# A change to a kernel

A Trainium2 kernel in raw Bass. Each change is traced through the code before it is run; then its result is given, and at the end why.

## The inputs

From the reference program:

~~~python
D_MODEL = 1024
BATCH = 1
SEQ = 512
DEPTH = 2
DEC_BATCH = 8
DEC_SEQ = 16
PAST_LEN = 256
CHUNK = 64
D_CONV = 512
N_CONV_HEADS = 8
CONV_WIDTH = 3
D_POOL = 512
POOL_WINDOWS = (2, 4, 8, 16)
N_POOL_GROUPS = len(POOL_WINDOWS)
POOL_GROUP = D_POOL // N_POOL_GROUPS
POOL_STATE = max(POOL_WINDOWS) - 1
D_MIX = D_CONV + D_POOL
D_IN = 3 * D_CONV + D_POOL
D_FF = 2816
N_MEM = 256
N_XHEADS = 4
XHEAD_DIM = D_MODEL // N_XHEADS
EPS = 1e-6
kernel_name = "hybrid_conv_pool_streaming_encoder_step"
_drawn_inputs = setup_inputs
def setup_inputs(seed: int = 0) -> dict:
    key = jax.random.key(seed)
    ks = jax.random.split(key, 24)
    nrm = lambda k, shape, s: jax.random.normal(k, shape, jnp.float32) * s
    return {
        "x_prompt": nrm(ks[0], (BATCH, SEQ, D_MODEL), 1.0),
        "x_sample": nrm(ks[1], (DEC_BATCH, DEC_SEQ, D_MODEL), 1.0),
        "mem_prompt": nrm(ks[2], (BATCH, N_MEM, D_MODEL), 1.0),
        "cache_mem_k": nrm(ks[3], (DEPTH, DEC_BATCH, N_MEM, N_XHEADS, XHEAD_DIM), 1.0),
        "cache_mem_v": nrm(ks[4], (DEPTH, DEC_BATCH, N_MEM, N_XHEADS, XHEAD_DIM), 1.0),
        "state_conv": nrm(ks[5], (DEPTH, DEC_BATCH, CONV_WIDTH - 1, D_CONV), 1.0),
        "state_pool": nrm(ks[6], (DEPTH, DEC_BATCH, POOL_STATE, D_POOL), 1.0),
        "ffn_norm": 1.0 + nrm(ks[7], (DEPTH, 2, D_MODEL), 0.05),
        "ffn_w_in": nrm(ks[8], (DEPTH, 2, D_MODEL, 2 * D_FF), D_MODEL ** -0.5),
        "ffn_w_out": nrm(ks[9], (DEPTH, 2, D_FF, D_MODEL), D_FF ** -0.5),
        "mix_norm": 1.0 + nrm(ks[10], (DEPTH, D_MODEL), 0.05),
        "mix_w_in": nrm(ks[11], (DEPTH, D_MODEL, D_IN), D_MODEL ** -0.5),
        "conv_w": nrm(ks[12], (DEPTH, CONV_WIDTH, D_CONV), CONV_WIDTH ** -0.5),
        "pool_w": nrm(ks[13], (DEPTH, N_POOL_GROUPS, POOL_GROUP, POOL_GROUP), POOL_GROUP ** -0.5),
        "pool_scale": 1.0 + nrm(ks[14], (DEPTH, D_POOL), 0.05),
        "mix_w_out": nrm(ks[15], (DEPTH, D_MIX, D_MODEL), D_MIX ** -0.5),
        "xattn_norm": 1.0 + nrm(ks[16], (DEPTH, D_MODEL), 0.05),
        "mem_norm": 1.0 + nrm(ks[17], (DEPTH, D_MODEL), 0.05),
        "xattn_wq": nrm(ks[18], (DEPTH, D_MODEL, D_MODEL), D_MODEL ** -0.5),
        "xattn_wkv": nrm(ks[19], (DEPTH, D_MODEL, 2 * D_MODEL), D_MODEL ** -0.5),
        "xattn_wo": nrm(ks[20], (DEPTH, D_MODEL, D_MODEL), D_MODEL ** -0.5),
        "final_norm": 1.0 + nrm(ks[21], (D_MODEL,), 0.05),
    }
def setup_inputs(seed=0):
    import zlib
    import numpy as np
    out = dict(_drawn_inputs(seed))
    spreads = {}
    factors = {'xattn_norm': 8.0}
    for name, (base, spread) in spreads.items():
        noise = np.random.default_rng([zlib.crc32(name.encode()), seed]).standard_normal(out[name].shape)
        drawn = base * np.exp(spread * noise) if base else spread * noise
        out[name] = __import__('jax').numpy.asarray(drawn.astype(out[name].dtype))
    for name, factor in factors.items():
        out[name] = (out[name] * factor).astype(out[name].dtype)
    return out
~~~

## The kernel

This version passes the check below. Parts that the changes do not touch are left out, as marked.

~~~python
import concourse.bass as bass
from concourse import mybir
from contextlib import ExitStack
D = 1024
P = 128
DEPTH = 2
TP, NB, TD = 512, 8, 16
T = TP + NB * TD
HT = T // 2
DC = 512
DFF = 2816
NMEM = 256
# ... lines 13 to 16 left out
KC = D // P
# ... lines 18 to 21 left out
G_FFN, G_NEXT, G_MIX, G_ATT, G_MEM, G_PSCALE, G_CONV = (0, 8), 16, 24, 32, 40, 48, 52
N_FFN = 25
# ... lines 24 to 28 left out
N_MIX = 34
# ... lines 30 to 33 left out
N_ATT = 41
I_FFN = (0, N_FFN + N_MIX + N_ATT)
# ... lines 36 to 49 left out
STEPS = 7
# ... lines 51 to 56 left out
F_B11, F_B21, F_N1, F_B22, F_N2, F_T3, F_T4 = range(7)
# ... lines 58 to 60 left out
def weights_at(h):
    r, strassen = h % H_LAYER, None
    swapped = H_KV <= r < H_WO
    for f in (H_FFN0, H_FFN1):
        if f <= r < f + RING_FFN:
# ... lines 66 to 70 left out
            strassen = r % STEPS if r < n else None
# ... lines 72 to 79 left out
class Counts:
    def __init__(self, eng, sems, settled, settles=False):
        self.settled = settled
        self.eng, self.sems, self.n, self.last, self.settles = eng, sems, {}, None, settles
    def value(self, name, more=0):
        return self.n.get(name, 0) + more
    def take(self, name, n=1):
        self.n[name] = self.n.get(name, 0) + n
        self.eng.wait_ge(self.sems[name], self.value(name))
        if self.settles:
            self.settle()
    def settle(self):
        self.eng.sem_inc(self.settled, 1)
    def note(self, name, n=1):
        self.n[name] = self.n.get(name, 0) + n
    def did(self, name):
        self.note(name)
        self.last = name
    def own(self):
        if self.last:
            self.eng.wait_ge(self.sems[self.last], self.value(self.last))
def program(nc, x_prompt, x_sample, mem_prompt, cache_k, cache_v, state_conv, state_pool, ffn_norm,
# ... lines 102 to 108 left out
    with ctx:
        def sb(name, shape, dt=f32):
            return ctx.enter_context(nc.sbuf_tensor(name, shape, dt))
        xT = sb("xT", [P, KC, T])
        XF = sb("XF", [P, 17920], f32r)
        low = nc.sbuf_base
# ... lines 115 to 118 left out
        F = nc.alloc_sbuf_tensor_at("F", [P, 11392], f32, offset=low - 7680 * 4)
        Mf, mrow3, stage = F[:, 2048:9088], F[:, 9088:10624], F[:, 10624:11392]
# ... lines 121 to 126 stand in the diff
        memT = sb("memT", [P, KC, NMEM])
        sqsum = sb("sqsum", [P, T])
        rstd = sb("rstd", [P, T])
        ident = sb("ident", [P, P])
        onesd = sb("onesd", [P, P])
# ... lines 132 to 139 left out
        tmp = [Mf[:, i * T:(i + 1) * T] for i in range(4)]
        gate, val = tmp[0:2], tmp[2:4]
        sq = [Mf[:, 5632 + i * T:5632 + (i + 1) * T] for i in range(2)]
# ... lines 143 to 148 stand in the diff
        p_ext = [Mf[:, 2580 + i * 776:2580 + i * 776 + PX] for i in range(2)]
        u_ext = [Mf[:, 4132 + i * UX:4132 + (i + 1) * UX] for i in range(2)]
# ... lines 151 to 166 left out
        names = """prod_ready m_copied psum_read sum_made gate_f32 diff_made b12_made q_made t4_made
            x_loaded0 x_loaded1 x_loaded2 x_loaded3 x_loaded4 x_copied mem_copied counts_made mem_loaded rows_loaded misc_loaded consts raw_full0 raw_full1 w_hi w_ready item_ready
            item_done mem_sq mem_ms mem_rstd xn_hi x_sq xn_ready sq_added norm_log rstd_ready gate_silu hid_f32
            hid_hi hid_ready par_ready pw_hi pw_ready part_hi memx_ready exp_done prob_ready nmax_ready nmax_dec mem_scaled settled_sp settled_pool settled_act settled_dve settled_pe stage_free stage_sent
            kv_sent k_sent kv_clear dec_zeroed k_turned k_copied scores_done q_placed dec_exp p_scaled p_turned p_placed
            raw_used o_copied o_turned o_hi o_placed a_step v_step gain_loaded ms_made ms_read y_turned y_made y_sent""".split()
        S = {n: ctx.enter_context(nc.semaphore(n)) for n in names}
        def slot_of(n):
            return (n + N_PRO + sum(n >= k for k in SKIPS)) % 4
        def in_slots(w):
            b = slot_of(I_FFN[w] + 1)
            return (b, (b + 3) % 4), (b + 1) % 4, (b + 2) % 4
        def form(f):
            return XF[:, f * 2560:(f + 1) * 2560].rearrange("p (a k t) -> p a k t", a=2, k=4)
        def value(f, k, n=1):
            o = f * 2560 - 10240 + 1280 + k * HT
            return F[:, o:o + n * HT]
# ... lines 184 to 190 left out
        def bank(s, b, lo=0, hi=512):
            return psum[:, (2 * s + b) * 512 + lo:(2 * s + b) * 512 + hi]
# ... lines 193 to 212 left out
        def turned_output(i):
            return bank(OUT_SLOT, 0).rearrange("p (b c h t) -> p b c h t", b=2, c=2, h=4)[:, :, i, :, 0:16]
        block = ctx.enter_context(nc.Block())
        @block.sync
        def _(sp):
# ... lines 218 to 223 left out
            used = [0, 0]
            ring = [0]
            def load(u, ap, k=KC):
# ... lines 227 to 229 left out
                ring[0] += 2
                used[u] = ring[0]
# ... lines 232 to 237 left out
            def freed(u):
                if used[u]:
                    sp.wait_ge(S["w_ready"], used[u])
                    c.settle()
            def ffn_loads(l, w):
                for g, (k, g0) in enumerate(zip(GROUPS, GSTART)):
                    for i in range(0, k // 2):
# ... lines 245 to 251 stand in the diff
                            freed(u)
                            load(u, ffn_w_out[ds(l, 1), w, g0 * P:(g0 + k) * P, ds(i * 512 + u * 256, 256)], k)
# ... lines 254 to 298 left out
        def _(pool):
# ... lines 300 to 304 left out
            nc.gpsimd.memset(onesd[:, :], 1.0 / D).then_inc(S["consts"], 1)
# ... lines 306 to 342 left out
            pool.wait_ge(S["item_done"], done_value(DEPTH - 1, I_FFN[1] + FFN_OUT[2]))
            pool.dma_start(gain_row, final_norm.partition_broadcast(P)).then_inc(S["gain_loaded"], 16)
        @block.scalar
        def _(act):
            c = Counts(act, S, S["settled_act"])
            def split(h):
                strassen, u, half, opens = weights_at(h)
                if strassen and u < 2:
                    c.take(f"raw_full{u}", 32)
                elif strassen and u in (2, 5):
                    c.take("sum_made", 3 if u == 2 else 1)
                elif opens:
                    c.take(f"raw_full{u}", 16)
                c.own()
                nc.scalar.activation(w_half(0, h), raw_half(h), ACT.Copy).then_inc(S["w_hi"], 1)
                c.did("w_hi")
            def hi_part(m, gcol):
                c.own()
                nc.scalar.activation(X[:, 0, m, :], xT[:, m, :], ACT.Copy, scale=parl[:, gcol + m:gcol + m + 1])\
                    .then_inc(S["xn_hi"], 1)
                c.did("xn_hi")
            def square(m, forms=False):
                c.own()
                nc.scalar.activation(sqsum[:, :] if m == 0 else (sq_forms if forms else sq)[m % 2], xT[:, m, :], ACT.Square)\
                    .then_inc(S["x_sq"], 1)
                c.did("x_sq")
            def form_hi(out, in_, scale):
                c.own()
                nc.scalar.activation(out, in_, ACT.Copy, scale=scale).then_inc(S["xn_hi"], 1)
                c.did("xn_hi")
            def gain(gcol, m):
                return parl[:, gcol + m:gcol + m + 1]
            def first_half(k, gcol):
                form_hi(form(F_B11)[:, 0, k, :], xT[:, k, 0:HT], gain(gcol, k))
            def gained(k, gcol):
                c.own()
                nc.scalar.activation(value(F_T3, k), xT[:, k, HT:T], ACT.Copy, scale=gain(gcol, k))\
                    .then_inc(S["b12_made"], 1)
                c.did("b12_made")
# ... lines 382 to 391 stand in the diff
                    gained(m, gcol)
                    difference(m, gcol)
                else:
                    second_half(m - 4, gcol)
            def third_form():
                form_hi(form(F_T3)[:, 0, :, :], value(F_T3, 0, 4).rearrange("p (k t) -> p k t", k=4), 1.0)
            def late_forms(gcol):
                for k in range(4):
                    form_hi(form(F_B22)[:, 0, k, :], xT[:, 4 + k, HT:T], gain(gcol, 4 + k))
            def last_form():
                c.take("t4_made", 4)
                form_hi(form(F_T4)[:, 0, :, :], value(F_T4, 0, 4).rearrange("p (k t) -> p k t", k=4), -1.0)
            def norm_part(m, gcol, forms):
                if forms:
# ... lines 406 to 408 left out
                square(m, forms)
            def rms(n):
                c.take("item_ready")
                act.wait_ge(S["counts_made"], PS + 1)
                c.own()
                nc.scalar.activation(two(rstd[:, :]), tok(slot_of(n)), ACT.Ln, bias=eps).then_inc(S["norm_log"], 1)
                c.did("norm_log")
                c.note("item_done")
                c.own()
                nc.scalar.activation(rstd[:, :], rstd[:, :], ACT.Exp, scale=-0.5).then_inc(S["rstd_ready"], 1)
                c.did("rstd_ready")
            def hidden_hi(out, v):
                c.take("hid_f32")
                c.own()
                nc.scalar.activation(out, v, ACT.Copy).then_inc(S["hid_hi"], 1)
                c.did("hid_hi")
# ... lines 425 to 427 left out
            for i in range(2):
                c.own()
                nc.scalar.activation(Mf[:, 5 * D:6 * D], mem_rows[:, i, :], ACT.Square,
                                     accum_out=small[:, i:i + 1]).then_inc(S["mem_sq"], 1)
                c.did("mem_sq")
            act.wait_ge(S["mem_ms"], 1)
            c.own()
            nc.scalar.activation(small[:, 2:4], small[:, 2:4], ACT.Sqrt).then_inc(S["mem_rstd"], 1)
            c.did("mem_rstd")
            for t in (1, 3):
                act.wait_ge(S["item_ready"], t + 2)
                c.own()
                nc.scalar.activation(xT[:, :, t * P:(t + 1) * P], slot((t + 1) % 4).rearrange("p (k t) -> p k t", k=KC),
                                     ACT.Copy).then_inc(S["x_copied"], 1)
                c.did("x_copied")
            c.note("item_ready", N_PRO)
            c.take("item_done", 4)
            c.note("item_done", 4)
            c.take("par_ready")
# ... lines 447 to 452 stand in the diff
                nc.scalar.activation(memT[:, :, i * P:(i + 1) * P], slot(2 + i).rearrange("p (k t) -> p k t", k=KC),
                                     ACT.Copy).then_inc(S["mem_copied"], 1)
# ... lines 455 to 468 stand in the diff
                    act.wait_ge(S["hid_ready"], before - 4 + seen)
# ... lines 470 to 475 stand in the diff
                nc.scalar.activation(buf[:, 0:HT], buf[:, 0:HT], ACT.Silu, scale=sign).then_inc(S["gate_silu"], 1)
                c.did("gate_silu")
# ... lines 478 to 509 stand in the diff
                split(h + 7)
                result_hi(mid1, 2 * i, 0)
                silu(mid5, -1.0)
                result_hi(mid5, 2 * i + 1, 1)
                c.take("prod_ready")
                split(h + 8)
                silu(mid2)
                c.take("prod_ready")
                if ends:
                    result_hi(mid2, 2 * i, 1)
                    c.take("prod_ready")
                    silu(last_res)
                    split(h + 9)
                    result_hi(last_res, 2 * i + 1, 0)
                    split(h + 10)
                else:
                    split(h + 9)
                    result_hi(mid2, 2 * i, 1)
                    c.take("prod_ready")
                    split(h + 10)
                c.note("hid_ready", 4)
            def update(m, h, gcol=None, more=True, forms=False):
                c.take("item_ready")
                c.take("item_done")
                if gcol is not None:
                    norm_part(m, gcol, forms)
                if more:
                    split(h + 4)
            def mix_rows(l):
                act.wait_ge(S["hid_ready"], c.value("hid_ready"))
# ... lines 540 to 544 left out
                act.dma_start(mrow[0:NB * 2, 2, :], state_conv[ds(l, 1)].rearrange("a b t f -> (a b t) f"))\
                    .then_inc(S["misc_loaded"], 16)
            def ffn(l, w, last=False):
# ... lines 548 to 553 stand in the diff
                    for m in range(KC):
                        c.take("item_ready")
                        c.take("item_done")
                        if g == 2 and last:
                            square(m)
                        elif g == 2:
                            norm_part(m, (G_MIX, G_NEXT)[w], w == 1)
                        if not (g == 2 and last and m >= 4):
                            split(h + m + 4)
                        if g == 2 and w == 0 and m == 0:
# ... lines 564 to 571 stand in the diff
                c.own()
                nc.scalar.activation(pw[:, 0, :, :], mrow[:, 0, :].rearrange("p (g f) -> p g f", g=4), ACT.Copy)\
                    .then_inc(S["pw_hi"], 1)
                c.did("pw_hi")
# ... lines 576 to 578 left out
                for kind, e in MIX_STEPS:
                    c.take("item_ready")
                    if (kind, e) == ("P", 0):
                        rms(I_MIX + 1)
                    n = I_MIX + (M_PW[e] if kind == "W" else 0)
                    if kind == "W":
                        c.own()
                        nc.scalar.activation(two(H[:, 0, 4 + e, :]), tok(slot_of(n)), ACT.Copy,
                                             scale=parl[:, G_PSCALE + e:G_PSCALE + e + 1]).then_inc(S["part_hi"], 1)
                        c.did("part_hi")
# ... lines 589 to 592 left out
                    if kind == "B":
# ... lines 594 to 600 left out
                def mem_hi():
                    for k in range(KC):
                        c.own()
                        nc.scalar.activation(memx[:, 0, k, :], memT[:, k, :], ACT.Copy,
                                             scale=parl[:, G_MEM + k:G_MEM + k + 1]).then_inc(S["part_hi"], 1)
                        c.did("part_hi")
                for m in range(KC):
                    c.take("item_ready")
                    if m == 0:
                        rms(I_ATT)
# ... lines 611 to 613 left out
                    c.own()
                    nc.scalar.activation(H[:, 0, m, :], val[m % 2], ACT.Copy).then_inc(S["hid_hi"], 1)
                    c.did("hid_hi")
                    c.note("hid_ready")
                    split(hl + H_Q + 4 + m)
                def part_hi(out, in_):
                    c.own()
                    nc.scalar.activation(out, in_, ACT.Copy).then_inc(S["part_hi"], 1)
                    c.did("part_hi")
                h = hl + H_KV
                for kind, e in ATT_STEPS:
                    c.take("item_ready")
                    n = dict(K=A_KB, k=A_TK, V=A_VB, S=A_S, T=A_TP, O=A_PV)[kind][e]
                    s = slot_of(I_ATT + n)
                    if kind == "k":
                        part_hi(KTp[:, 0, 2 * e:2 * e + 2, :], bank(s, 0).rearrange("p (c m) -> p c m", c=2))
                    if kind == "V":
                        if e >= 2:
                            c.take("k_sent", 5 if e == 2 else 1)
                        c.own()
# ... lines 634 to 657 left out
                def copy_keys(first):
                    for j in range(4):
# ... lines 660 to 664 left out
                        c.did("k_copied")
                def exps():
                    c.take("nmax_dec")
                    for b in range(2):
                        c.own()
                        last = "dec_exp" if b else "a_step"
                        nc.scalar.activation(p_dec[:, b, :], bank(SCORE_SLOT, 0, b * 256, (b + 1) * 256), ACT.Exp,
                                             bias=small[:, 40 + b:41 + b], scale=1.0 / 16,
                                             accum_out=small[:, 42 + b:43 + b]).then_inc(S[last], 1)
                        c.did(last)
                def output_hi(n):
                    c.take("o_turned")
                    for i in range(2):
                        c.own()
# ... lines 679 to 682 left out
                        c.did(last)
# ... lines 684 to 695 left out
                for m in range(KC):
                    update(m, hl + H_WO + m, G_FFN[1], True, True)
                ffn(l, 1, l + 1 == DEPTH)
            act.wait_ge(S["ms_read"], 2)
            c.own()
# ... lines 701 to 707 left out
        def _(dve):
            c = Counts(dve, S, S["settled_dve"])
            TT = nc.vector.tensor_tensor
            def step(name="v_step"):
                c.own()
                c.did(name)
                return S[name]
            def split(h):
                c.take("w_hi")
                s = step("w_ready")
                TT(w_half(1, h), raw_half(h), w_half(0, h).bitcast(f32), ALU.subtract).then_inc(s, 1)
            def weight_sums(h, *which):
                for i in which if weights_at(h)[0] else ():
                    if i < 2:
                        dve.wait_ge(S[f"raw_full{i}"], loads_before(h, i) + 32)
                    out, a, b = ((blocks(wsum), quarter(0, 1), quarter(0, 0)),
                                 (quarter(0, 1), quarter(0, 1), quarter(1, 1)),
                                 (quarter(0, 0), quarter(0, 0), quarter(0, 1)),
# ... lines 726 to 734 stand in the diff
                s = step("xn_ready")
                nc.vector.scalar_tensor_tensor(out=X[:, 1, m, :], in0=xT[:, m, :],
# ... lines 737 to 739 left out
            def add_square(m, forms=False):
                c.take("x_sq")
                if m:
                    s = step("sq_added")
                    TT(sqsum[:, :], sqsum[:, :], (sq_forms if forms else sq)[m % 2], ALU.add).then_inc(s, 1)
            def form_lo(f, k, in_, scale):
                c.take("xn_hi")
                s = step("xn_ready")
                hi = form(f)[:, 0, k, :].bitcast(f32)
                nc.vector.scalar_tensor_tensor(out=form(f)[:, 1, k, :], in0=in_, scalar=scale, in1=hi, op0=ALU.mult,
                                               op1=ALU.subtract).then_inc(s, 1)
            def gain(gcol, m):
                return parl[:, gcol + m:gcol + m + 1]
            def first_half(k, gcol):
                form_lo(F_B11, k, xT[:, k, 0:HT], gain(gcol, k))
            def differ(k):
                s = step("diff_made")
# ... lines 757 to 763 stand in the diff
                nc.vector.scalar_tensor_tensor(out=value(F_T3, k), in0=xT[:, m, HT:T], scalar=gain(gcol, m),
                                               in1=value(F_T3, k), op0=ALU.mult, op1=ALU.subtract).then_inc(s, 1)
# ... lines 766 to 773 stand in the diff
                    first_half(m, gcol)
                    difference(m, gcol)
                else:
                    second_half(m - 4, gcol)
            def third_form():
                c.take("xn_hi")
                s = step("xn_ready")
                TT(form(F_T3)[:, 1, :, :], value(F_T3, 0, 4).rearrange("p (k t) -> p k t", k=4),
                   form(F_T3)[:, 0, :, :].bitcast(f32), ALU.subtract).then_inc(s, 1)
            def late_forms(gcol):
                for k in range(4):
                    form_lo(F_B22, k, xT[:, 4 + k, HT:T], gain(gcol, 4 + k))
            def last_values(gcol):
                for k in range(4):
                    s = step("t4_made")
                    nc.vector.scalar_tensor_tensor(out=value(F_T4, k), in0=xT[:, 4 + k, 0:HT],
                                                   scalar=gain(gcol, 4 + k), in1=value(F_T4, k), op0=ALU.mult,
                                                   op1=ALU.subtract).then_inc(s, 1)
            def last_form():
                c.take("xn_hi")
                s = step("xn_ready")
                nc.vector.scalar_tensor_tensor(out=form(F_T4)[:, 1, :, :],
                                               in0=value(F_T4, 0, 4).rearrange("p (k t) -> p k t", k=4), scalar=-1.0,
                                               in1=form(F_T4)[:, 0, :, :].bitcast(f32), op0=ALU.mult,
                                               op1=ALU.subtract).then_inc(s, 1)
            def lo_part(m, gcol, forms):
                if forms:
# ... lines 801 to 803 left out
                add_square(m, forms)
            def scaled(out, n):
                s = step("item_done")
                TT(two(out), tok(slot_of(n)), two(rstd[:, :]), ALU.mult).then_inc(s, 1)
# ... lines 808 to 818 left out
            nc.vector.tensor_copy(par[:, :], bank(0, 0, 0, N_PAR)).then_inc(s, 1)
            def layer_gains(l):
                s = step()
                nc.vector.tensor_copy(parl[:, 0:G_MIX], par[:, ds(l * 2 * KC, 3 * KC)]).then_inc(s, 1)
                for g, r in zip((G_MIX, G_ATT, G_MEM), range(R_GAINS, R_PSCALE, 2 * KC)):
                    s = step()
                    nc.vector.tensor_copy(parl[:, g:g + KC], par[:, ds(l * KC + r, KC)]).then_inc(s, 1)
                s = step()
                nc.vector.tensor_copy(parl[:, G_PSCALE:G_CONV], par[:, ds(l * 4 + R_PSCALE, 4)]).then_inc(s, 1)
                s = step("par_ready")
                nc.vector.tensor_copy(parl[:, G_CONV:], par[:, ds(l * 12 + R_CONV, 12)]).then_inc(s, 1)
            layer_gains(0)
            for t in range(5):
# ... lines 832 to 835 left out
                nc.vector.tensor_copy(xT[:, :, t * P:(t + 1) * P],
                                      slot((t + 1) % 4).rearrange("p (k t) -> p k t", k=KC)).then_inc(s, 1)
            dve.wait_ge(S["x_copied"], 2)
            c.own()
            dve.sem_inc(S["item_done"], 2)
            c.note("item_done", 2)
# ... lines 842 to 862 stand in the diff
                c.take("item_ready", taken)
                c.take("rstd_ready")
                c.own()
                dve.sem_inc(S["item_done"], 1)
                c.note("item_done")
            def combine(buf, s_, prod, mid):
                dve.wait_ge(S["prod_ready"], prod)
                dve.wait_ge(S["m_copied"], mid)
                s = step("psum_read")
                TT(two(buf), tok(s_), two(buf), ALU.add).then_inc(s, 1)
            def normed(buf, t, both):
                s = step("gate_f32")
                r = rstd[:, t * HT:(t + 1) * HT]
                if both:
                    TT(two(buf), two(buf), r.unsqueeze(1).broadcast_to([P, 2, HT]), ALU.mult).then_inc(s, 1)
                else:
                    TT(buf[:, 0:HT], buf[:, 0:HT], r, ALU.mult).then_inc(s, 1)
            def gated_up(buf, v, sign):
                c.take("gate_silu")
                s = step("hid_f32")
                nc.vector.scalar_tensor_tensor(out=buf[:, HT:T], in0=v, scalar=sign, in1=buf[:, 0:HT], op0=ALU.mult,
                                               op1=ALU.mult).then_inc(s, 1)
            def result_lo(buf, chunk, t):
                c.take("hid_hi")
                s = step("hid_ready")
                TT(H[:, 1, chunk, t * HT:(t + 1) * HT], buf[:, HT:T],
                   H[:, 0, chunk, t * HT:(t + 1) * HT].bitcast(f32), ALU.subtract).then_inc(s, 1)
            pairs_done = [0]
            def last_normed(A, both):
                dve.wait_ge(S["prod_ready"], STEPS * pairs_done[0])
                s = step("gate_f32")
                if both:
                    nc.vector.scalar_tensor_tensor(out=two(last_res), in0=tok(A), scalar=-1.0,
                                                   in1=rstd[:, 0:HT].unsqueeze(1).broadcast_to([P, 2, HT]),
                                                   op0=ALU.mult, op1=ALU.mult).then_inc(s, 1)
                else:
                    nc.vector.scalar_tensor_tensor(out=last_res[:, 0:HT], in0=bank(A, 0, 0, HT), scalar=-1.0,
                                                   in1=rstd[:, 0:HT], op0=ALU.mult, op1=ALU.mult).then_inc(s, 1)
            def last_gated(A, both):
                if both:
                    gated_up(last_res, last_res[:, HT:T], 1.0)
                else:
# ... lines 905 to 924 stand in the diff
                    if i:
                        last_normed(before, both)
                    normed(mid1, 0, both)
                    split(h + 4)
                    if i:
                        last_gated(before, both)
                    split(h + 5)
# ... lines 932 to 938 stand in the diff
                normed(mid5, 1, both)
                split(h + 7)
                combine(mid2, C, STEPS * n + 6, 3 * n + 2)
                weight_sums(h + 7, 1)
                gated_up(mid5, mid5[:, HT:T], -1.0)
                normed(mid2, 1, both)
                weight_sums(h + 7, 2)
                split(h + 8)
                gated_up(mid2, mid2[:, HT:T], 1.0)
                pairs_done[0] += 1
                if ends:
                    result_lo(mid5, 2 * i + 1, 1)
                    last_normed(A, both)
                    result_lo(mid2, 2 * i, 1)
                    last_gated(A, both)
                    split(h + 9)
                    result_lo(last_res, 2 * i + 1, 0)
                    split(h + 10)
                else:
                    split(h + 9)
                    result_lo(mid5, 2 * i + 1, 1)
                    weight_sums(h + 7, 3)
                    split(h + 10)
                    result_lo(mid2, 2 * i, 1)
            def update(m, n, h, scale, gcol=None, more=True, forms=False):
                c.take("item_ready")
                s = step("item_done")
                x = two(xT[:, m, :])
                nc.vector.scalar_tensor_tensor(out=x, in0=tok(slot_of(n)), scalar=scale, in1=x, op0=ALU.mult,
                                               op1=ALU.add).then_inc(s, 1)
# ... lines 969 to 975 stand in the diff
                s = step()
                nc.vector.scalar_tensor_tensor(out=xT[:, m, :], in0=last_res, scalar=0.5, in1=xT[:, m, :],
                                               op0=ALU.mult, op1=ALU.add).then_inc(s, 1)
                split_sums(h + 4, m)
            def ffn(l, w, last=False):
                h = l * H_LAYER + (H_FFN0, H_FFN1)[w]
                A, B, C = in_slots(w)
                for g, k in enumerate(GROUPS):
                    for i in range(0, k // 2):
                        pair(w, i, A, B, C, h, g == 0 and i == 0, g == 2, 2 * i + 2 == k)
                        h += STEPS
                    n = I_FFN[w] + FFN_OUT[g]
                    for m in range(KC):
                        if g < 2:
                            scaled_update(m, n + m, h + m)
                        elif last:
                            update(m, n + m, h + m, 0.5, None, False)
                            add_square(m)
                            if m < 4:
                                split(h + m + 4)
                        else:
# ... lines 997 to 1004 stand in the diff
                c.take("pw_hi")
                s = step("pw_ready")
# ... lines 1007 to 1010 left out
                nc.vector.tensor_copy(Mf[:, 5448:5928], bank(slot_of(I), 0, 0, 480)).then_inc(s, 1)
                s = step("item_done")
                nc.vector.tensor_copy(Mf[:, 5928:5992], bank(slot_of(I), 1, 0, 64)).then_inc(s, 1)
# ... lines 1014 to 1018 left out
                def pooled(e):
# ... lines 1020 to 1023 left out
                    s_ = slot_of(n)
                    s = step()
                    TT(p[:, PS:PS + HT], bank(s_, 0, 0, HT), r[:, 0:HT], ALU.mult).then_inc(s, 1)
                    s = step()
                    TT(p[:, PS + HT:PS + TP], bank(s_, 1, 0, TP - HT), r[:, HT:TP], ALU.mult).then_inc(s, 1)
                    s = step("item_done")
                    TT(samples(p, PS + TP, PS + 16)[:, :, PS:], samples(bank(s_, 1), TP - HT, 16),
# ... lines 1031 to 1054 left out
                def state_rows(n, rows):
                    c.take("stage_free")
                    s_ = slot_of(n)
                    s = step()
                    r = 4 * (rows + 16)
                    nc.vector.tensor_copy(stage[0:r, 0:2, :], two(bank(s_, 0))[0:r]).then_inc(s, 1)
                    s = step("item_done")
                    nc.vector.tensor_copy(stage[0:16, 2, :], bank(s_, 1, 0, 256)[0:16, :]).then_inc(s, 1)
# ... lines 1063 to 1203 left out
                def maxima():
                    c.take("scores_done", 4)
                    s = step()
                    nc.vector.tensor_reduce(small[:, 46:48], two(bank(SCORE_SLOT, 0)), axis=AX.X, op=ALU.max).then_inc(s, 1)
# ... lines 1208 to 1218 left out
                def place_probabilities():
                    c.take("p_turned")
                    s = step("p_placed")
                    nc.vector.tensor_copy(Mf[:, 512:1024], bank(SCORE_SLOT, 1)).then_inc(s, 1)
# ... lines 1223 to 1229 left out
                def copy_output():
                    c.take("raw_used", 2)
                    s = step("o_copied")
                    nc.vector.tensor_copy(o_dec, bank(OUT_SLOT, 1)).then_inc(s, 1)
# ... lines 1234 to 1257 left out
            nc.vector.tensor_scalar(small[:, 0:5], bank(3, 0, 0, 5), EPS, None, ALU.add).then_inc(s, 1)
# ... lines 1259 to 1269 left out
        def _(pe):
            c = Counts(pe, S, S["settled_pe"])
            mm = nc.tensor.matmul
# ... lines 1273 to 1294 left out
            def norm_sum(s):
                for b in range(2):
                    last = mm(bank(s, b, 0, HT), onesd[:, :], sqsum[:, b * HT:(b + 1) * HT], start=True, stop=True)
# ... lines 1298 to 1305 left out
            def chunk_ready(name):
                at = {}
                def ready(k):
                    at.setdefault(k, c.value(name, k + 1))
                    pe.wait_ge(S[name], at[k])
                return ready
            pe.wait_ge(S["consts"], 3)
            pe.wait_ge(S["rows_loaded"], 16 * PARAM_LOADS)
            turn(bank(0, 0, 0, N_PAR), mrow[0:N_PAR, 0, 0:P], N_PAR).then_inc(S["item_ready"], 1)
# ... lines 1315 to 1330 left out
            def stage_first(n, h):
                c.take("item_done", 1)
                xn = chunk_ready("xn_ready")
                token_item(n + 1, h, X[:, :, :, :], ready=xn)
                c.note("xn_ready", KC)
                norm_item(n)
            def four(n, h, moving, K=KC, ready=None):
                for m in range(4):
                    token_item(n + m, h + m, moving, K, ready if m == 0 else None)
            pairs_done = [0]
            def product(s, h, out, start, ready=None):
                c.take("w_ready")
                for k in range(4):
                    if ready:
                        pe.wait_ge(S["xn_ready"], ready(k))
                    for n, (a, b) in enumerate(((0, 0), (0, 1), (1, 0))):
                        for e in range(2):
                            last = mm(bank(out, e, 0, HT), w_half(a, h)[:, e * 4 + k, :], form(FORMS[s])[:, b, k, :],
                                      start=(start and k == 0 and n == 0), stop=(k == 3 and n == 2),
                                      skip_group_check=not start)
                last.then_inc(S["prod_ready"], 1)
            def pair(w, i, A, B, C, h, first):
                n, v = pairs_done[0], c.value("xn_ready")
                pairs_done[0] += 1
                ready = (lambda k: v + 2 * k + 1, lambda k: v + 9 + 2 * k, lambda k: v + 10 + 2 * k,
# ... lines 1356 to 1362 stand in the diff
                    c.take("item_done")
                else:
                    pe.wait_ge(S["hid_ready"], c.value("hid_ready") - 4)
                product(0, h, A, True, ready[0])
                if i == 0:
                    c.take("item_done")
                else:
                    pe.wait_ge(S["psum_read"], 3 * n - 2)
# ... lines 1371 to 1383 stand in the diff
                product(5, h + 5, C, False, ready[5])
                pe.wait_ge(S["psum_read"], 3 * n + 2)
                product(6, h + 6, A, False, ready[6])
                c.note("hid_ready", 4)
                if first:
                    c.note("xn_ready", N_FORM)
            def ffn(l, w):
                h = l * H_LAYER + (H_FFN0, H_FFN1)[w]
                A, B, C = in_slots(w)
                c.take("item_done")
                for g, k in enumerate(GROUPS):
                    hid = c.value("hid_ready")
                    for i in range(0, k // 2):
                        pair(w, i, A[i % 2], B, C, h, g == 0 and i == 0)
                        h += STEPS
                    n = I_FFN[w] + FFN_OUT[g]
                    def part(m, q0, q1):
                        for q in range(q0, q1):
                            pe.wait_ge(S["hid_ready"], hid + 4 * (q // 2) + 3 + q % 2)
                            last = three_passes([bank(slot_of(n + m), b, 0, HT) for b in range(2)], q, k,
# ... lines 1404 to 1406 left out
                    if g < 2:
                        pe.wait_ge(S["hid_ready"], c.value("hid_ready") - 4)
# ... lines 1409 to 1421 left out
            for l in range(0, DEPTH):
# ... lines 1423 to 1427 left out
                s = slot_of(I)
                for g in range(4):
                    turn(bank(s, 0, g * 120, (g + 1) * 120), mrow[0:120, 1, g * P:(g + 1) * P], 120)
                for g in range(4):
                    last = turn(bank(s, 1, g * 16, (g + 1) * 16), mrow[0:16, 2, g * P:(g + 1) * P], 16)
                last.then_inc(S["item_ready"], 1)
                c.note("item_ready")
                def state_item(n, ext, n0, after):
                    c.take("item_done")
                    pe.wait_ge(S[after[0]], after[1])
                    s = slot_of(n)
                    r = 4 * (n0 + 16)
                    for j in range(2):
                        for i in range(2):
                            turn(bank(s, 0, i * 256 + j * P, i * 256 + (j + 1) * P)[0:r],
                                 ext[j][:, n0 + TP + i * r:n0 + TP + (i + 1) * r])
                        last = turn(bank(s, 1, j * P, (j + 1) * P)[0:16, :], ext[j][:, n0 + TP - 16:n0 + TP])
# ... lines 1445 to 1670 left out
~~~

## The check

Each version is built for the chip and then run in the instruction-level simulator with its race detector on. The run must end, and the outputs must be finite and agree with the reference within bounds. A version can fail by a data race, a semaphore race, a deadlock, NaN or inf, wrong values, a read of memory that it has not written, or a refusal by the build. The simulator fills memory that was never written with NaN and refuses most reads of bytes that still belong to an earlier tile.

## Change 1, to the kernel above

~~~diff
--- before.py
+++ after.py
@@ -121,6 +121,7 @@
         mrow = mrow3.rearrange("p (a d) -> p a d", a=3)
         stage = stage.rearrange("p (a d) -> p a d", a=3)
         H = sb("H", [P, 2, KC, T], f32r)
+        HS = nc.alloc_sbuf_tensor_at("HS", [P, 2 * KC * T], f32, offset=nc.sbuf_base - 2 * KC * T * 4)
         Hf = H[:, :, :, :].bitcast(f32)
         raw = sb("raw", [P, 2, 2048])
         W = sb("W", [P, 2, 4, 1024], f32r)
@@ -143,6 +144,7 @@
         mid1, mid2 = sq
         wsum, mid5, last_res = mrow3[:, 0:1024], F[:, 10112:10752], F[:, 10752:11392]
         sq_forms = [last_res, mid2]
+        sq_held = [HS[:, (m + 4 + 4 * (m // 4)) * T:(m + 5 + 4 * (m // 4)) * T] for m in range(KC)]
         diff = [mid5[:, 0:HT], mid5[:, HT:T]]
         PX = PS + TP + NB * (PS + 16)
         UX = 2 + TP + NB * 18
@@ -245,7 +247,7 @@
                         for u in range(2):
                             freed(u)
                             load_rows(l, w, i * 256 + g0 * P, u)
-                        used[0], used[1] = ring[0] + 4, ring[0] + STEPS
+                        used[0], used[1] = ring[0] + (5 if g == 0 and i == 0 else 4), ring[0] + STEPS
                         ring[0] += STEPS
                     for i in range(0, 2):
                         for u in range(2):
@@ -382,10 +384,14 @@
             def difference(k, gcol):
                 c.take("diff_made")
                 form_hi(form(F_N1)[:, 0, k, :], diff[k % 2], gain(gcol, k))
-            def second_half(k, gcol):
+            def second_value(k, gcol):
                 form_hi(form(F_B21)[:, 0, k, :], xT[:, 4 + k, 0:HT], gain(gcol, 4 + k))
+            def negated(k):
                 c.take("q_made")
                 form_hi(form(F_N2)[:, 0, k, :], value(F_T4, k), -1.0)
+            def second_half(k, gcol):
+                second_value(k, gcol)
+                negated(k)
             def forms_of(m, gcol):
                 if m < 4:
                     first_half(m, gcol)
@@ -447,6 +453,9 @@
             for k in range(4):
                 first_half(k, G_FFN[0])
             split(0)
+            for k in range(4):
+                second_value(k, G_FFN[0])
+            split(1)
             act.wait_ge(S["item_ready"], N_PRO)
             for i in range(2):
                 c.own()
@@ -455,14 +464,10 @@
                 c.did("mem_copied")
             for k in range(4):
                 gained(k, G_FFN[0])
-            for k in range(4):
-                second_half(k, G_FFN[0])
-                if k == 1:
-                    split(1)
-            split(2)
-            for k in range(4):
-                difference(k, G_FFN[0])
-            split(3)
+            def held_square(m):
+                c.own()
+                nc.scalar.activation(sq_held[m], xT[:, m, :], ACT.Square).then_inc(S["x_sq"], 1)
+                c.did("x_sq")
             def middle(out, s, seen):
                 before = c.value("hid_ready")
                 if before:
@@ -470,6 +475,16 @@
                 c.own()
                 nc.scalar.activation(two(out), tok(s), ACT.Copy).then_inc(S["m_copied"], 1)
                 c.did("m_copied")
+            c.take("prod_ready")
+            middle(mid1, in_slots(0)[0][0], 1)
+            split(2)
+            for k in range(4):
+                negated(k)
+                held_square(k)
+            split(3)
+            for k in range(4):
+                difference(k, G_FFN[0])
+                held_square(4 + k)
             def silu(buf, sign=1.0):
                 c.take("gate_f32")
                 c.own()
@@ -478,32 +493,43 @@
             def result_hi(buf, chunk, t):
                 hidden_hi(H[:, 0, chunk, t * HT:(t + 1) * HT], buf[:, HT:T])
             def pair(l, w, i, A, C, h, first, ends):
-                c.take("prod_ready")
-                middle(mid1, A, 1)
-                split(h + 4)
-                if first:
+                gcol = G_NEXT if l and not w else G_FFN[w]
+                begins = first and l + w == 0
+                if begins:
+                    c.take("prod_ready", 2)
+                    middle(mid2, A, 3)
+                    split(h + 4)
                     third_form()
+                    split(h + 5)
                     late_forms(G_FFN[w])
-                if first and l + w == 0:
-                    for m in range(KC):
-                        if m >= 3:
-                            act.wait_ge(S["sq_added"], m - 2)
-                        square(m, True)
-                c.take("prod_ready")
-                split(h + 5)
-                if first:
+                    c.take("prod_ready")
+                    middle(mid5, C, 2)
+                    rms(I_FFN[w])
                     last_form()
-                if i:
-                    silu(last_res)
-                c.take("prod_ready")
-                split(h + 6)
-                if first:
-                    act.wait_ge(S["sq_added"], 7 * (4 * l + 3 * w + 1))
-                middle(mid2, A, 3)
-                c.take("prod_ready")
-                middle(mid5, C, 2)
-                if first:
-                    rms(I_FFN[w])
+                    split(h + 6)
+                    c.take("prod_ready")
+                else:
+                    c.take("prod_ready")
+                    middle(mid1, A, 1)
+                    split(h + 4)
+                    if first:
+                        third_form()
+                        late_forms(gcol)
+                    c.take("prod_ready")
+                    split(h + 5)
+                    if first:
+                        last_form()
+                    if i:
+                        silu(last_res)
+                    c.take("prod_ready")
+                    split(h + 6)
+                    if first:
+                        act.wait_ge(S["sq_added"], 7 * (4 * l + 3 * w))
+                    middle(mid2, A, 3)
+                    c.take("prod_ready")
+                    middle(mid5, C, 2)
+                    if first:
+                        rms(I_FFN[w])
                 silu(mid1)
                 if i:
                     result_hi(last_res, 2 * i - 1, 0)
@@ -548,6 +574,8 @@
                 h = l * H_LAYER + (H_FFN0, H_FFN1)[w]
                 A, B, C = in_slots(w)
                 for g, k in enumerate(GROUPS):
+                    if g == 1 and l and not w:
+                        c.take("par_ready")
                     for i in range(0, k // 2):
                         pair(l, w, i, A[i % 2], C, h, g == 0 and i == 0, 2 * i + 2 == k)
                         h += STEPS
@@ -564,8 +592,6 @@
                             mix_rows(l)
                     h += KC
             for l in range(0, DEPTH):
-                if l:
-                    c.take("par_ready")
                 ffn(l, 0)
                 hl = l * H_LAYER
                 c.take("misc_loaded", 48)
@@ -726,9 +752,9 @@
                                  (quarter(1, 0), quarter(1, 0), quarter(0, 0)))[i]
                     s = step("sum_made")
                     TT(out, a, b, ALU.add).then_inc(s, 1)
-            def split_sums(h, m):
+            def split_sums(h, m, last=False):
                 split(h)
-                if 3 <= m < 7:
+                if 3 <= m < (6 if last else 7):
                     weight_sums(h + 4 - m, m - 3)
             def lo_only(m, gcol):
                 c.take("xn_hi")
@@ -757,7 +783,11 @@
                 TT(diff[k % 2], xT[:, k, 0:HT], xT[:, k, HT:T], ALU.subtract).then_inc(s, 1)
             def difference(k, gcol):
                 form_lo(F_N1, k, diff[k % 2], gain(gcol, k))
-            def second_half(k, gcol):
+            def second_value(k, gcol):
+                form_lo(F_B21, k, xT[:, 4 + k, 0:HT], gain(gcol, 4 + k))
+            def negated(k):
+                form_lo(F_N2, k, value(F_T4, k), -1.0)
+            def mixed_values(k, gcol):
                 m = 4 + k
                 c.take("b12_made")
                 s = step()
@@ -766,8 +796,10 @@
                 s = step("q_made")
                 nc.vector.scalar_tensor_tensor(out=value(F_T4, k), in0=xT[:, k, 0:HT], scalar=gain(gcol, k),
                                                in1=value(F_T3, k), op0=ALU.mult, op1=ALU.add).then_inc(s, 1)
-                form_lo(F_B21, k, xT[:, m, 0:HT], gain(gcol, m))
-                form_lo(F_N2, k, value(F_T4, k), -1.0)
+            def second_half(k, gcol):
+                mixed_values(k, gcol)
+                second_value(k, gcol)
+                negated(k)
             def forms_of(m, gcol):
                 if m < 4:
                     differ(m)
@@ -842,21 +874,30 @@
             for k in range(4):
                 first_half(k, G_FFN[0])
             split(0)
-            weight_sums(0, 0, 1, 2)
+            weight_sums(0, 0)
+            for k in range(4):
+                second_value(k, G_FFN[0])
+            split(1)
+            weight_sums(0, 1, 2)
             dve.wait_ge(S["mem_copied"], 2)
             c.own()
             dve.sem_inc(S["item_done"], 2)
             c.note("item_done", 2)
+            mixed_values(0, G_FFN[0])
+            for k in range(1, 4):
+                mixed_values(k, G_FFN[0])
+                negated(k - 1)
+                if k == 1:
+                    split(2)
+            differ(0)
+            differ(1)
+            negated(3)
+            split(3)
             for k in range(4):
-                second_half(k, G_FFN[0])
-                if k == 1:
-                    split(1)
-            split(2)
-            for k in range(4):
-                differ(k)
                 difference(k, G_FFN[0])
-            weight_sums(0, 3)
-            split(3)
+                if k < 2:
+                    differ(k + 2)
+            c.note("x_sq", KC)
             dve.wait_ge(S["counts_made"], PS)
             c.n["item_ready"] = N_PRO
             def first_item(taken=2):
@@ -905,20 +946,33 @@
                     gated_up(last_res, bank(A, 1, 0, HT), -1.0)
             def pair(w, i, A, B, C, h, first, both, ends):
                 n = pairs_done[0]
+                gcol = G_NEXT if n and not w else G_FFN[w]
                 A, before = A[i % 2], A[(i + 1) % 2]
-                if first:
+                if first and n == 0:
+                    weight_sums(h, 3)
                     split(h + 4)
                     third_form()
+                    split(h + 5)
                     late_forms(G_FFN[w])
                     last_values(G_FFN[w])
-                if first and n == 0:
-                    for m in range(KC):
-                        add_square(m, True)
-                combine(mid1, B, STEPS * n + 2, 3 * n + 1)
-                if first:
+                    combine(mid1, B, STEPS * n + 2, 3 * n + 1)
+                    last_form()
+                    combine(mid5, A, STEPS * n + 5, 3 * n + 3)
+                    split(h + 6)
+                    first_item(1)
+                    normed(mid1, 0, both)
+                elif first:
+                    weight_sums(h, 3)
+                    split(h + 4)
+                    third_form()
+                    late_forms(gcol)
+                    last_values(gcol)
+                    combine(mid1, B, STEPS * n + 2, 3 * n + 1)
                     split(h + 5)
                     last_form()
                     split(h + 6)
+                    if gcol == G_NEXT:
+                        layer_gains(1)
                     first_item(1)
                     normed(mid1, 0, both)
                 else:
@@ -932,7 +986,8 @@
                     split(h + 6)
                 weight_sums(h + 7, 0)
                 gated_up(mid1, mid1[:, HT:T], 1.0)
-                combine(mid5, A, STEPS * n + 5, 3 * n + 3)
+                if n:
+                    combine(mid5, A, STEPS * n + 5, 3 * n + 3)
                 if i:
                     result_lo(last_res, 2 * i - 1, 0)
                 result_lo(mid1, 2 * i, 0)
@@ -969,7 +1024,7 @@
                 if gcol is not None:
                     lo_part(m, gcol, forms)
                 if more:
-                    split_sums(h + 4, m)
+                    split_sums(h + 4, m, forms)
             def scaled_update(m, n, h):
                 c.take("item_ready")
                 scaled(last_res, n)
@@ -997,8 +1052,6 @@
                             update(m, n + m, h + m, 0.5, (G_MIX, G_NEXT)[w], True, w == 1)
                     h += KC
             for l in range(0, DEPTH):
-                if l:
-                    layer_gains(l)
                 ffn(l, 0)
                 hl = l * H_LAYER
                 I = I_MIX
@@ -1356,7 +1409,7 @@
                          lambda k: v + 2 * k + 2, lambda k: v + 17, lambda k: v + 18 + k,
                          lambda k: v + N_FORM)
                 if n == 0:
-                    ready = (lambda k: k + 1, lambda k: 5 + 2 * k, lambda k: 6 + 2 * k, lambda k: 13 + k) + ready[4:]
+                    ready = tuple((lambda k, r=r: r + k) for r in (1, 5, 9, 13)) + ready[4:]
                 if not first:
                     ready = (None,) * STEPS
                 if i < 2:
@@ -1371,13 +1424,21 @@
                 product(1, h + 1, B, True, ready[1])
                 pe.wait_ge(S["m_copied"], 3 * n + 1)
                 product(2, h + 2, A, False, ready[2])
-                if first:
+                if first and n:
                     norm_item(I_FFN[w])
                 if i == 0:
                     c.take("item_done")
                 else:
                     pe.wait_ge(S["psum_read"], 3 * n)
                 product(3, h + 3, C, True, ready[3])
+                if n == 0:
+                    pe.wait_ge(S["x_sq"], KC)
+                    for b in range(2):
+                        for m in range(KC):
+                            last = mm(bank(slot_of(I_FFN[w]), b, 0, HT), onesd[:, :],
+                                      sq_held[m][:, b * HT:(b + 1) * HT], start=(m == 0), stop=(m == KC - 1))
+                    last.then_inc(S["item_ready"], 1)
+                    c.note("item_ready")
                 pe.wait_ge(S["m_copied"], 3 * n + 2)
                 product(4, h + 4, A, False, ready[4])
                 pe.wait_ge(S["m_copied"], 3 * n + 3)
~~~

### Trace

1. The hunks in order.
 - HS: an f32 view over the last 2*KC*T*4 bytes before `nc.sbuf_base`, directly after `H` is made. `sq_held[m]`: slices 4..7 and 12..15 of HS.
 - SP: `used[0]` becomes `ring[0] + 5` for the first pair of group 0.
 - ACT: `second_half` is cut into `second_value` and `negated`. The prologue is reordered, `held_square` is added, and one `prod_ready` take and `middle(mid1, ...)` move into the prologue.
 - ACT `pair`: a `begins` branch with its own takes, and an else branch. `gcol` is new, and the `sq_added` target loses 7.
 - ACT `ffn`: `par_ready` is taken at group 1 of layer 1.
 - DVE: `split_sums` gains `last`; `mixed_values` is new; the prologue is reordered; `c.note("x_sq", KC)` is added; `pair` gets a first-of-all branch; `layer_gains(1)` moves into `pair`.
 - PE: new `ready` offsets for n == 0, and sixteen norm matmuls from `sq_held` after product 3.

2. HS addresses. H is [P, 2, KC, T], so 2*8*640 floats per partition, and HS covers the same count ending at the base. Slices 4..7 are H[:, 0, 4..7] and 12..15 are H[:, 1, 4..7]. Does a hidden result overwrite one before PE reads it? Pair 0 writes chunks 0 and 1, pair 1 writes 2 and 3, pair 2 reaches 4. ACT passes `rms`, whose `c.take("item_ready")` follows the norm matmuls, during pair 0. That line closes it. An earlier tenant of H read by the prologue transposes would be covered by `act.wait_ge(S["item_ready"], N_PRO)`.

3. Norm matmuls. For each bank b the eight matmuls run with start at m == 0 and stop at m == 7, and the two groups lie in different banks. The page "PSUM — Partial Sum Buffer" in the Trainium skill says that a starting matmul clears bits only in its own bank, so the groups do not disturb each other. The operands are f32 with f32 `onesd`, N = 320, inside one bank. The wait `S["x_sq"] >= KC` matches eight `held_square` increments. `onesd` was written before `consts` reached 3.

4. Order of forms. ACT makes `xn_hi` in the order B11 x4, B21 x4, N2 x4, N1 x4, T3, B22 x4, T4. DVE takes the same order: `first_half`, `second_value`, `negated` 0..3, `difference` 0..3, `third_form`, `late_forms`, `last_form`. PE offsets 1, 5, 9, 13 agree, as do v + 17 and v + 18 + k. `differ(2)` follows `difference(0)`, which took the matching `xn_hi`, so `diff[0]` is free by then.

5. Prologue liveness. ACT waits for `prod_ready` 1 before split(2). Product 0 needs `w_ready` 1 and `xn_ready` 1..4, both earlier on ACT and DVE, and `item_done` 6, which DVE raises after `x_copied` 2; ACT makes those copies before the wait. Split(2) needs `sum_made` 3; DVE issues sums 0, 1, 2 before. No cycle here.

6. Count of ACT's `prod_ready` takes. PE increments it only in `product`, `last.then_inc(S["prod_ready"], 1)`, so seven per pair. Old `pair`: four takes (before mid1, before split(h+5), before split(h+6), before mid5), then the printed tail: after `result_hi(mid5, ...)`, after `silu(mid2)`, and one in each `ends` arm. That is 7 = STEPS.

7. New first pair. The prologue takes 1, giving 1. `c.take("prod_ready", 2)` gives 3. The take before `middle(mid5, C, 2)` gives 4. After `split(h + 6)` stands one more `c.take("prod_ready")`, giving 5. The tail is unchanged and still has three: 6, 7, 8. So pair 0 consumes 8, not 7. Is one of the tail takes removed? The hunk covers old lines 478 to 509, ending at `result_hi(last_res, 2 * i - 1, 0)`; the tail lies after and no later hunk touches it.

8. Does this surplus stop pair 0? The take of 5 needs product 4, which needs `m_copied` 2, `w_ready` for h+4 and the T3 form; all are given earlier. DVE's `combine(mid5, A, 5, 3)` needs the same product and ACT's mid5 copy, before split(h+6). The takes 6 and 7 are products 5 and 6. Take 8, before `split(h + 10)`, needs product 0 of pair 1, whose weights are split(h+7), already done, and whose slot is freed by `first_item`. So pair 0 ends, and ACT's target is one ahead.

9. A middle pair, pair 1 with `else`. Takes are 9, 10, 11, 12. At 12 it waits for product 4, which needs `m_copied` 5 (`3 * n + 2`); mid1 and mid2 have given 4 and 5. Then 13 and 14 are products 5 and 6, and 15 is product 0 of pair 2. That needs `hid_ready` 4 (`c.value - 4` after two notes), which pair 1 supplies when it finishes `last_res` of pair 0. It runs, still one ahead.

10. The last pair of group 0. It has `ends` true. With q pairs in the group ACT's last take is 7q + 1, placed in the arm:
 `result_hi(mid2, 2 * i, 1)`, `c.take("prod_ready")`, `silu(last_res)`, ..., `result_hi(last_res, 2 * i + 1, 0)`.
 So ACT needs product 0 of group 1's first pair before it makes the last hidden chunk. PE has issued 7q products, and its next `pair` call comes only in the next turn of `for g, k in enumerate(GROUPS)`, after the group's output parts. A part over the last chunk waits `hid + 4 * (q // 2) + 3 + q % 2`, the full `hid_ready` count. The last increment is DVE's `result_lo(last_res, ...)`, behind `c.take("hid_hi")`, which ACT gives only after the blocked take. ACT waits for PE, PE for DVE, DVE for ACT. Lines 1409 to 1421 are left out, but the next `pair` is reached only through the loop and the parts need that last chunk.

11. Remaining places. `sq_added` loses seven increments, and ACT's target drops by 7 in step; norm_item's body is left out. `layer_gains(1)` runs after `last_values` and `last_form` of layer 1's first pair; ACT takes `par_ready` in group 1. The G_NEXT gains replace G_FFN[0] in that pair on both engines. The SP change only delays a load by one more `w_ready`, and split(h+4) depends on no such load by the printed lines.

12. Weighing. The surplus take is in straight-line code and closes a three-engine cycle at the end of the first group on every schedule. No race or bad value was found earlier in the printed lines; the new HS accesses are ordered by `x_sq` and `item_ready`. The forecast is a hang in the first feed-forward block of layer 0.

Verdict before the run: it deadlocks (chance of passing: 6 in 100).

### Result

The version failed with a data race.

~~~text
RaceCondition: Single-core race (core 0)
READ(F_49) without proper synchronization with prior op WRITE(F_49) which is Activation instruction #71, but this READ is only synchronized with Activation instructions through #70.
Prior Instruction I-1238 : ACT Activation wait:S[w_hi]>=11 out=[dt.float32@F_49_set+7680:[[11392, 128], [1, 640]]] in=[dt.float32@psum_set:[[4096, 128], [512, 2], [1, 320]], 0, 1, 0] func=ActivationFunctionType.Copy  update:S[m_copied]++1
Current Instruction I-5809 : DVE TensorTensor wait:S[gate_f32]>=4 out=[dt.float32@F_49_set+7680:[[11392, 128], [1, 320]]] in=[dt.float32@F_49_set+7680:[[11392, 128], [1, 320]], dt.float32@rstd_set:[[640, 128], [1, 320]]] op=AluOpType.mult  update:S[gate_f32]++1
~~~

## Trying a fix

The READ is DVE's `normed(mid1, 0, both)` in pair 1: F+7680 is `mid1`, and its wait `gate_f32` 4 counts pair 0's three `normed` calls and `last_normed`. The WRITE, ACT #71, is pair 1's `middle(mid1, A, 1)`, after eleven splits (`w_hi` 11). The change moved `combine(mid1, B, STEPS * n + 2, 3 * n + 1)` into the two first-pair branches; `else` got none. So pair 1 lacks the wait for `m_copied` 4, the addition of B and one `psum_read`. A repair needs that call at the head of `else`, its former place; a bare wait would leave the sum and the count short. The other two combines remain on every path. Separately, steps 7 and 10 hold: the begins branch's last `prod_ready` take is the eighth against seven products, so it goes too.

~~~diff
--- before.py
+++ after.py
@@ -508,5 +508,4 @@
                     last_form()
                     split(h + 6)
-                    c.take("prod_ready")
                 else:
                     c.take("prod_ready")
@@ -977,4 +976,5 @@
                     normed(mid1, 0, both)
                 else:
+                    combine(mid1, B, STEPS * n + 2, 3 * n + 1)
                     if i:
                         last_normed(before, both)
~~~

Every pair again has three combines, so `psum_read` meets PE's 3n targets and `mid1` is read after its copy. ACT takes 1 + 2 + 1 + 3 = 7 products in pair 0, and `split(h + 7)` still follows product 3, the last user of its weight slot. The remaining risk is a later fault that the stop at pair 1 hid: the moved `layer_gains(1)` and the late fourth weight sum depend partly on left-out lines. The printed counts agree, so a pass is likely. Chance of passing: 79 in 100.

The patched version passed the check.

The pass confirms that the two hunks together suffice; it proves neither alone, and the surplus take was never seen to hang. The deleted take is not itself the eighth, as the text before the run says: it is ACT's fifth in pair 0, and the three takes after it bring the total to eight. The restored `combine` cures the fault: it brings back the ordering, the `B` term and the third `psum_read`. The deleted take ordered nothing that the later lines need. The patch gives up no part of the change. The patched version was not run on a chip.

## Why change 1 failed

Engines synchronise only through semaphores, as the page "Trainium Architecture — The Big Picture" in the Trainium skill says, so a read on DVE needs a wait that covers ACT's write. Before the change, `dve.wait_ge(S["m_copied"], mid)` inside `combine` protected `normed` in every pair. `last_normed` waits only on `prod_ready`, besides DVE's own last instruction. A chip would be harmed too, since the code also drops the `B` term.

The trace in hindsight. No step visited the `else` branch of DVE's `pair`. Step 1 lists "`pair` gets a first-of-all branch" and misses that the common call was removed. Step 9 closes pair 1 with "It runs" after counting only ACT's and PE's waits. Asking which line makes DVE wait for ACT's copy before `normed(mid1, 0, both)` would have shown none.

The `psum_read` count shows it too: in the failing version a non-first pair gives two increments, while PE still waits for `3 * n`. A pair 2 with i != 0 would need 6 against 5 given, likely a stall (not run). Step 10 says that PE has issued all 7q products of the group without counting `psum_read`, so its path to the end of the group was not shown to be open. "Steps 7 and 10 hold", written before the fix was run, is therefore too strong: the wait cycle of step 10 could be reached only with `combine` back, if group 0 has a pair 2.

Step 12's "No race or bad value was found earlier in the printed lines" is false, since the race is met in pair 1, and so is its forecast of a hang as the first failure. The surplus take of steps 7 to 10 recounts correctly, 8 against 7, and the patched version does not have it.

To carry over. When a change moves a shared call into some branches of an if, check that every remaining branch still makes it or can do without what it did, and list the waits and increments that the call carried for the reads that follow.
